# A change to a kernel

A Trainium2 kernel in raw Bass. Each change is traced through the code before it is run; then its result is given, and at the end why.

## The inputs

From the reference program:

~~~python
D_MODEL = 1024
BATCH = 1
SEQ = 256
DEPTH = 2
N_HEADS_A = 8
HEAD_DIM_A = 64
KV_LATENT = 256
IDX_HEADS = 8
IDX_DIM = 64
TOPK_MAX = 256
Q_BLOCK = 128
SSM_D_INNER = 1024
SSM_HEADS = 16
SSM_HEAD_DIM = SSM_D_INNER // SSM_HEADS
SSM_GROUPS = 2
SSM_STATE = 128
SSM_CONV = 4
SSM_CHUNK = 128
SC_WIDTH = D_MODEL
SC_CONV = 3
D_FF = -(-8 * D_MODEL // (3 * 256)) * 256
EPS = 1e-6
A_SIZES = (N_HEADS_A * HEAD_DIM_A, KV_LATENT, IDX_HEADS * IDX_DIM, IDX_DIM, IDX_HEADS)
B_SIZES = (SSM_D_INNER, SSM_D_INNER + 2 * SSM_GROUPS * SSM_STATE, SSM_HEADS)
D_IN_EVEN = sum(A_SIZES) + sum(B_SIZES)
D_OUT_EVEN = N_HEADS_A * HEAD_DIM_A + SSM_D_INNER
DEPTH_2 = 1
NORM_EPS = 1e-6
HG_HEADS = 4
HG_KDIM = 128
HG_VDIM = 128
HG_CHUNK = 64
HG_WIDTH = HG_HEADS * HG_KDIM
ATT_GROUPS = ((128, 1), (512, 4), (2048, 16))
ATT_N_GROUPS = 3
ATT_HEADS_PER_GROUP = 4
ATT_HEAD_DIM = 64
ATT_BLOCK = 128
ATT_WIDTH = ATT_N_GROUPS * ATT_HEADS_PER_GROUP * ATT_HEAD_DIM
PEER_HEADS = 8
def setup_inputs(seed=0):
    out = dict(first_inputs(seed))
    for name, value in second_inputs(seed + 1).items():
        if name != "x":
            out[name + "_2"] = value
    return out
def setup_inputs(seed=0):
    import zlib
    import numpy as np
    out = dict(_drawn_inputs(seed))
    spreads = {}
    factors = {'l0_kv_norm': 4.246,
     'l1_ffn_norm': 2.712,
     'norm1_g_2': 2.761,
     'hg_norm_g_2': 13.186,
     'hg_lb_logits_2': 43.493,
     'q_norm_g_2': 6.319,
     'k_norm_g_2': 25.147,
     'norm2_g_2': 24.288}
    for name, (base, spread) in spreads.items():
        noise = np.random.default_rng([zlib.crc32(name.encode()), seed]).standard_normal(out[name].shape)
        drawn = base * np.exp(spread * noise) if base else spread * noise
        out[name] = __import__('jax').numpy.asarray(drawn.astype(out[name].dtype))
    for name, factor in factors.items():
        out[name] = (out[name] * factor).astype(out[name].dtype)
    return out
~~~

## The kernel

This version passes the check below. Parts that the changes do not touch are left out, as marked.

~~~python
from contextlib import ExitStack
import concourse.bass as bass
import numpy as np
from concourse import mybir
ALU = mybir.AluOpType
ACT = mybir.ActivationFunctionType
AX = mybir.AxisListType
F32 = mybir.dt.float32
F32R = mybir.dt.float32r
U32 = mybir.dt.uint32
P = 128
S = 256
NT = S // P
D = 1024
KC = D // P
FF = 2816
FC = FF // P
EPS = 1e-6
UNIT = 1024
SLOTS = 4
HALF = UNIT // 2
HSLOTS = 4
AHEAD = 2
H_A, DH_A, KV = 8, 64, 256
TOPK = 64
SSM_H, SSM_G, SSM_R, SSM_P = 16, 2, 8, 64
NSMALL = H_A + SSM_H
HEAD_GROUPS = 6
HG_H, HG_C = 4, 64
GROUPS = 3
DILATION = (1, 4, 16)
DH_B = 64
PEER_H, PEER_K, NKEYS = 8, 16, 128
GATED = 56
EARLY = NKEYS - GATED
BUILD_ITERS = 2
BUILD_UNITS = GATED // BUILD_ITERS
PICKED = 32
T = S - PICKED
LANES = P // PICKED
FETCH = 3
GROUPS_OF_4 = T // 4
BUILD_GROUPS = GROUPS_OF_4 // BUILD_ITERS
assert BUILD_UNITS == BUILD_GROUPS
PICK_GROUPS = [7 + 5 * s // 2 for s in range(20)]
PICK_UNITS = [2 + (13 * s) // 5 for s in range(PICKED - 20)] + [37 + (8 * s) // 3 for s in range(PICKED)]
FETCH_UNITS = {PICK_GROUPS[s - FETCH] + 3: s for s in range(FETCH, 20 + FETCH) if PICK_GROUPS[s - FETCH] + 3 < GATED}
STAGED = 3
SPILL_LAG = 5
BACK = 8
BIG = 1e30
MARK = -3e38
VEC = {}
_n = 0
for _name, _w in (("attn_norm", 8), ("ffn0_norm", 8), ("conv_norm", 8), ("ffn1_norm", 8),
                  ("norm1", 8), ("norm2", 8), ("ssm_norm", 8), ("xbc_w", 48), ("xbc_b", 12),
                  ("sc_w", 24), ("hg_norm", 1), ("lb", 8), ("q_norm", 1), ("k_norm", 1), ("final_norm", 8)):
    VEC[_name] = (_n, _n + _w)
    _n += _w
NVEC = _n
ROW = {}
_n = 0
for _name, _w in (("kv_norm", KV), ("A_log", SSM_H), ("dt_bias", SSM_H), ("D", SSM_H)):
    ROW[_name] = (_n, _n + _w)
    _n += _w
NROW = _n
LATE_SCALE = (0, 1, 2, 3, 5, 6)
SUMS_BEFORE = {1: 0, 2: 1, 3: 2, 5: 3, 6: 5}
SCALED_SUMS = (1, 2, 3)
NTH = {0: 0, 1: 1, 2: 2, 3: 3, 6: 4}
class Phase:
    def __init__(self, name, iters, units, first):
        assert iters == 1 or units % SLOTS == 0
        self.name, self.iters, self.units, self.first = name, iters, units, first
def pipeline_phases(name, n, m, up):
    iters = (n - 1) // m
    left = n - iters * m
    return [(f"{name}_head", 1, up), (f"{name}_loop", iters, m * (up + 1)),
            (f"{name}_tail", 1, (left - 1) * (up + 1) + 1)]
def stream_phases():
    out = [("l0_index", 1, 8),
           ("l0_feature", 1, 16),
           ("l0_z", 1, KC),
           ("l0_out", 1, 12)]
    out += pipeline_phases("ffn0", FC, 4, 2)
    out += pipeline_phases("sc", KC, 2, 3)
    out += pipeline_phases("ffn1", FC, 4, 2)
    out += [("l2_token", 1, KC + 2),
            ("l2_mix", 1, 24),
# ... lines 90 to 96 stand in the diff
        phases[name] = Phase(name, iters, units, first)
        first += iters * units
    return phases, first
PHASES, NUNITS = stream_phases()
def loop_turns(n, m, q):
    return len(range(q, n, m))
X_BANKS = (6, 7, 2, 3, 6, 7, 2, 3, 6, 7, 6, 7)
def bank_turns():
    out = []
    def norm(n):
        out.extend((f"hT{n}_{j}", (4, 6, 5, 7)[j], 1) for j in range(4))
    def attention(name, n, logit_banks, at, pt, o):
        for i in range(n + 2):
            if i < n:
                for b in range(logit_banks[i]):
                    out.append((f"{name}_s{i}_{b}", at[i % len(at)] + b, 1))
            if 1 <= i <= n:
                for b in range(logit_banks[i - 1]):
                    out.append((f"{name}_pT{i - 1}_{b}", pt + b, 1))
            if i >= 2:
                out.append((f"{name}_o{i - 2}", o[i % len(o)], 1))
    norm(0)
    out += [("rb0", 7, 1), ("idx0", 0, 1), ("idx1", 1, 1), ("idx2", 2, 1), ("ckv0", 3, 1), ("ckv1", 4, 1)]
    out += [("small", 5, 1), ("q0", 6, 1), ("q1", 7, 1)]
    out += [("il0", 0, 1), ("il1", 1, 1), ("il2", 2, 1), ("il3", 5, 1)]
    out += [("cT", 3, 1), ("KT0", 4, 1), ("KT1", 3, 1), ("il4", 0, 1), ("il5", 1, 1), ("V0", 4, 1), ("V1", 3, 1)]
    for i in range(HEAD_GROUPS):
        out += [(f"dsa_s{i}", 0, 1), (f"dsa_pT{i}", 4, 1)]
    out += [("dsa_o0", 5, 1), ("dsa_o1", 5, 1)]
    out += [(f"xu{u}", X_BANKS[u], 1) for u in range(12)]
    out += [("acs", 1, 1), ("BT", 1, 1), ("cb", 0, 1), ("ab0", 3, 1), ("xsT0", 1, 1), ("xsT2", 2, 1)]
    out += [("ab1", 0, 1), ("ab4", 4, 1), ("ab5", 5, 1)]
    out += [("z_0", 2, 1), ("z_2", 3, 1), ("z_1", 6, 1), ("z_3", 7, 1)]
    out += [("xsT1", 1, 1), ("xsT3", 0, 1), ("ab2", 4, 1), ("ab3", 5, 1), ("st0", 1, 1), ("st1", 0, 1)]
    out += [("yd0", 1, 1), ("oT0", 0, 1), ("ab6", 4, 1), ("ab7", 5, 1), ("yd2", 0, 1), ("yo0", 1, 1)]
    out += [("yd1", 1, 1), ("oT1", 0, 1), ("yd3", 0, 1), ("yo1", 1, 1)]
    out += [("acc0_0", 4, 1), ("acc0_2", 5, 1), ("acc0_1", 2, 1), ("acc0_3", 3, 1)]
    out += [("yT0", 0, 1), ("yT1", 1, 1), ("yT2", 6, 1), ("yT3", 7, 1)]
    for n, name, chunks in ((1, "ffn0", FC), (2, "sc", KC), (3, "ffn1", FC)):
        norm(n)
        out += [(f"rb{n}", 7, 1)]
        out += [(f"acc{n}_{k}", k, 1) for k in range(4)]
        m = 2 if name == "sc" else 4
        if name != "sc":
            for b in range(2):
                out += [(f"{name}_gate{b}", 4 + 2 * b, chunks // 2), (f"{name}_up{b}", 5 + 2 * b, chunks // 2)]
        else:
            out += [(f"{name}_up{q}", 4 + q, loop_turns(chunks, m, q)) for q in range(m)]
            out += [(f"{name}_gate{q}", 6 + q, loop_turns(chunks, 2, q)) for q in range(2)]
    norm(5)
    out += [("rb5", 7, 1)]
    out += [(f"tok_{k}", k, 1) for k in range(4)] + [("tok4", 4, 1), ("tok5", 5, 1)]
    out += [(f"mix{p}", 4 + p, 3) for p in range(4)] + [(f"gates{p}", 4 + p, 4) for p in range(2)]
    out += [("same0", 2, 1), ("same1", 3, 1), ("nssk0", 0, 1), ("nssk1", 1, 1), ("nssk2", 2, 1)]
    out += [("A0", 3, 1), ("A1", 0, 1), ("ksT0", 1, 1), ("ksT1", 2, 1), ("kv0", 3, 1), ("kv1", 0, 1), ("kv2", 1, 1)]
    out += [("ssqq", 2, 1), ("ho0", 7, 1), ("ho1", 7, 1), ("hss0", 7, 1), ("hss1", 7, 1)]
    attention("dil", NT * 4, [1, 2] * 4, (0,), 2, (6,))
    out += [("ybT", 4, 1)]
    for j in range(4):
        out += [(f"bra{j}", j % 2, 1), (f"brb{j}", 2 + j % 2, 1)]
    out += [(f"acc5_{k}", 4 + k, 1) for k in range(4)]
    norm(6)
    out += [("rb6", 2, 1)]
    out += [("pq0", 0, 2), ("pq1", 1, 2)]
    out += [(f"ps{j}", j % 4, 1) for j in range(8)]
    out += [(f"early{q}", 4 + q, EARLY // 4) for q in range(4)]
    out += [("sel0", 0, 1), ("sel1", 1, 1), ("iota", 1, 1)]
    out += [(f"G{q}", (0, 2, 3, 7)[q], GROUPS_OF_4 // 4) for q in range(4)]
    out += [(f"build{q}", 4 + q, loop_turns(GATED, 3, q)) for q in range(3)]
    out += [(f"acc6_{k}", (4, 5, 0, 2, 3, 1, 7, 6)[k], 1) for k in range(8)]
    out += [(f"picked_rows{k}", (4, 0, 5, 2)[k], 1) for k in range(4)]
    return out
ANNOUNCED_ELSEWHERE = ("idx", "ckv", "q0", "q1", "xu", "z_", "acc", "ffn0_", "sc_", "ffn1_", "tok", "mix",
                       "gates", "pq", "early", "build", "iota")
def count_turns():
    used, full, at = [0] * 8, [0] * 8, {}
    for name, bank, iters in bank_turns():
        at[name] = (bank, used[bank], full[bank])
# ... lines 175 to 179 left out
def build(nc, stream, x, vec, row, row2, kv_w, br_w, key_w, u_rows, v_rows, gain_row, spill, out):
# ... lines 181 to 185 left out
    with ctx:
# ... lines 187 to 225 left out
        class Plan:
            def __init__(self, at=0):
                self.at = at
            def take(self, size, split=None, **k):
                v = arena[:, self.at:self.at + size]
                self.at += size
                assert self.at <= ARENA, self.at
# ... lines 233 to 258 left out
        assert a.at <= ARENA - D
# ... lines 260 to 280 left out
        assert b.at <= ARENA - UNIT
# ... lines 282 to 300 left out
        assert c.at <= GATED * T
        G = arena[:, 0:NKEYS * T].rearrange("p (i t) -> p i t", t=T)
        copies = arena[:, NKEYS * T:NKEYS * T + D]
        fetched = arena[:, NKEYS * T + D:NKEYS * T + (1 + FETCH) * D].rearrange("p (b f) -> p b f", b=FETCH)
        assert NKEYS * T + (1 + FETCH) * D <= ARENA
        expert_sum = copies
# ... lines 307 to 310 left out
        pick_rms = rows[:, 4 * PICKED:4 * PICKED + 1]
# ... lines 312 to 336 left out
        def ev(name):
            if name not in events:
                events[name] = sem(name)
            return events[name]
        def number(phase, e, i=0, k=1, more=0):
# ... lines 342 to 346 left out
        def turn_of(phase, e, i=0, more=0):
# ... lines 348 to 350 left out
        def unit_in(phase, e, i=0):
# ... lines 352 to 356 left out
        def unit_used(phase, e, i=0):
# ... lines 358 to 381 left out
        class Chain:
# ... lines 383 to 390 left out
            def leave(self, iters):
                assert self.n - self.start == self.per, (self.n - self.start, self.per)
# ... lines 393 to 422 left out
            return v.rearrange("p (n f) -> p n f", f=head_group(i)[2])
        DIL_WIDTHS = [GROUPS * P * (i % NT + 1) for i in range(NT * 4)]
        block = ctx.enter_context(nc.Block())
        @block.sync
        def _(sp):
            for t in range(NT):
                sp.dma_start(X[:, t, :], x[t * P:(t + 1) * P, :]).then_inc(ev("x_loaded"), 16)
            spill_late = []
            def copy_last_tokens():
                sp.wait_ge(ev("h_scaled"), 4)
                sp.dma_start(fetched[:, 0, :], gain_row.partition_broadcast(P)).then_inc(ev("copies_in"), 16)
                for g in range(LANES):
                    lanes = slice(g * PICKED, (g + 1) * PICKED)
                    sp.dma_start(copies[lanes, :], X[last_tokens, 1, :]).then_inc(ev("copies_in"), 16)
                    sp.dma_start(pick_rms[lanes, :], stat[last_tokens, 7:8]).then_inc(ev("copies_in"), 16)
            def spread_picks():
                sp.wait_ge(ev("pick_index"), 1)
                for g in range(LANES):
                    lanes = slice(g * PICKED, (g + 1) * PICKED)
                    sp.dma_start(pick_index[lanes, :], index_u[last_tokens, lanes]).then_inc(ev("pick_index_in"), 16)
                    sp.dma_start(pick_gate[lanes, :], SEL[last_tokens, 1, 2, lanes]).then_inc(ev("pick_gate_in"), 16)
            def spill_one(n):
                sp.wait_ge(*read_out(f"build{n % 3}", n // 3))
                sp.dma_start(spill[n], stage[:, n % STAGED, :]) \
                    .then_inc(ev(f"spilled{n % STAGED}"), 16)
            def back_one(n):
                sp.dma_start(back[:, n % BACK, :], spill[n]).then_inc(ev(f"back{n % BACK}_in"), 16)
            for p in PHASES.values():
                if p.iters == 1:
                    for e in range(p.units):
                        if p.first + e >= SLOTS:
                            sp.wait_ge(split[slot(p.name, e)], turn_of(p.name, e))
                        sp.dma_start(ring[:, slot(p.name, e), :], stream[p.first + e]) \
                            .then_inc(loaded[slot(p.name, e)], 16)
                    if p.name == "l0_index":
                        sp.dma_start(kvw, kv_w).then_inc(ev("kv_w_loaded"), 16)
                elif p.name == "peer_build":
                    for n in range(GATED):
                        i, e = n // BUILD_UNITS, n % BUILD_UNITS
                        sp.wait_ge(split[slot(p.name, e)], turn_of(p.name, e, i))
                        sp.dma_start(ring[:, slot(p.name, e), :], stream[p.first + n]) \
                            .then_inc(loaded[slot(p.name, e)], 16)
                        if n >= SPILL_LAG:
                            spill_one(n - SPILL_LAG)
                    for n in range(GATED - SPILL_LAG, GATED):
                        spill_late.append(n)
                elif p.name == "peer_rest":
                    for n in range(GATED):
                        i, e = n // 4, n % 4
                        sp.wait_ge(split[slot(p.name, e)], turn_of(p.name, e, i))
                        sp.dma_start(ring[:, slot(p.name, e), :], stream[p.first + n]) \
                            .then_inc(loaded[slot(p.name, e)], 16)
                        if n > SLOTS and n - SLOTS + BACK - 1 < GATED:
                            sp.wait_ge(ev("reweighed"), n - SLOTS)
                            back_one(n - SLOTS + BACK - 1)
                elif p.name == "peer_late":
                    for n in range(EARLY):
                        i, e = n // 4, n % 4
                        sp.wait_ge(split[slot(p.name, e)], turn_of(p.name, e, i))
                        sp.dma_start(ring[:, slot(p.name, e), :], stream[p.first + n]) \
                            .then_inc(loaded[slot(p.name, e)], 16)
                        if spill_late:
                            spill_one(spill_late.pop(0))
                        if n == EARLY - BACK - 2:
                            for b in range(STAGED):
                                sp.wait_ge(ev(f"spilled{b}"), 16 * loop_turns(GATED, STAGED, b))
                            sp.wait_ge(*full("G3", GROUPS_OF_4 // 4 - 1))
                        if EARLY - BACK - 2 <= n < EARLY - 2:
                            back_one(n - (EARLY - BACK - 2))
                else:
                    with sp.Fori(0, p.iters) as i:
                        for e in range(p.units):
                            sp.wait_ge(split[slot(p.name, e)], turn_of(p.name, e, i))
                            sp.dma_start(ring[:, slot(p.name, e), :],
                                         stream[bass.ds(i * p.units + (p.first + e), 1), :, :]
                                         .rearrange("u p f -> p (u f)")).then_inc(loaded[slot(p.name, e)], 16)
                    if p.name == "peer_early0":
                        copy_last_tokens()
                    if p.name == "peer_early1":
                        spread_picks()
            for k in (0, 2, 1, 3):
                t, h = k // 2, k % 2
                sp.wait_ge(*read_out(f"picked_rows{k}"))
                sp.dma_start(out[t * P:(t + 1) * P, h * HALF:(h + 1) * HALF],
                             X[:, t, h * HALF:(h + 1) * HALF]).then_inc(stored, 16)
            sp.wait_ge(stored, 16 * 4)
        @block.gpsimd
        def _(pool):
            chain = Chain(pool, pool_chain)
            chain(nc.gpsimd.memset(ones[:], 1.0))
            nc.gpsimd.affine_select(ident[:], ones[:], [[-1, P]], ALU.is_equal, 0.0, 0, 1) \
                .then_inc(ev("ident_made"), 1)
            pool.dma_start(rows[:], row.partition_broadcast(P)).then_inc(ev("rows_loaded"), 16)
            chain(nc.gpsimd.tensor_scalar(zblk[:], ones[:], 0.0, None, ALU.mult))
            chain(nc.gpsimd.memset(epst[:], EPS))
            chain(nc.gpsimd.memset(eps64[:], DH_B * EPS))
            chain(nc.gpsimd.affine_select(tri, ones[:], [[1, P]], ALU.is_ge, 0.0, 0, -1))
            chain(nc.gpsimd.memset(block64, 0.0))
            chain(nc.gpsimd.memset(block64[0:64, 0:64], 1.0))
            chain(nc.gpsimd.memset(block64[64:128, 64:128], 1.0))
            chain(nc.gpsimd.memset(lower, 0.0))
            chain(nc.gpsimd.memset(lowerm, 0.0))
            chain(nc.gpsimd.affine_select(lower, lower, [[-1, 2 * P]], ALU.is_ge, -BIG, P, 1))
            chain(nc.gpsimd.affine_select(lowerm, lowerm, [[-1, 2 * P]], ALU.is_ge, -BIG, P, 1))
            chain(nc.gpsimd.tensor_scalar(lowerm, lowerm, -BIG, None, ALU.add))
            chain(nc.gpsimd.affine_select(band, lower, [[1, 2 * P]], ALU.is_ge, -BIG, 0, -1))
            nc.gpsimd.iota(iota128[:], [[1, P]], 0, 0,
                           allow_small_or_imprecise_dtypes=True).then_inc(ev("consts_made"), 1)
            def split_unit(phase, e, i=0):
                for k in range(2):
                    hs = half_slot(phase, e, k)
                    pool.wait_ge(*half_rounded(phase, e, i, k))
                    nc.gpsimd.tensor_tensor(w_lo[:, hs, :], ring[:, slot(phase, e), k * HALF:(k + 1) * HALF],
                                            w_hi[:, hs, :].bitcast(F32), ALU.subtract) \
                        .then_inc(split[slot(phase, e)] if k else first_split, 1)
            def fetch(s):
                if s == 0:
                    pool.wait_ge(ev("copies_made"), 1)
                    pool.wait_ge(ev("pick_index_in"), 16 * LANES)
                if s >= FETCH:
                    pool.wait_ge(ev("pick_used"), s - FETCH + 1)
                k = s % PICKED
                nc.gpsimd.indirect_dma_start(fetched[:, s % FETCH, :], None, (u_rows if s < PICKED else v_rows),
                                             bass.IndirectOffsetOnAxis(pick_index[:, k:k + 1], 0)) \
                    .then_inc(ev(f"fetched{s % FETCH}"), 16)
            def make_selector():
                pool.wait_ge(ev("copies_made"), 1)
                chain(nc.gpsimd.memset(selector[:], 0.0))
                into = selector[:, P - PICKED:P]
                for g in range(LANES):
                    chain(nc.gpsimd.tensor_tensor(into, into, ident[:, g * PICKED:(g + 1) * PICKED], ALU.add))
                pool.sem_inc(ev("selector_made"), 1)
            for p in PHASES.values():
                if p.name in ("peer_late", "peer_rest"):
                    continue
                if p.name == "peer_build":
                    begun = 0
                    for n in range(GATED):
                        split_unit(p.name, n % BUILD_UNITS, n // BUILD_UNITS)
                        if n == 1:
                            for s in range(FETCH):
                                fetch(s)
                            begun = FETCH
                        if n in FETCH_UNITS:
                            assert FETCH_UNITS[n] == begun
                            fetch(begun)
                            begun += 1
                    make_selector()
                    for s in range(begun, 2 * PICKED):
                        fetch(s)
                elif p.iters == 1:
                    for e in range(p.units):
                        split_unit(p.name, e)
                        if p.name == "l2_gates" and e == 12:
                            pool.wait_ge(ev("ya_ready"), 1)
                            pool.dma_start(branch_w, br_w).then_inc(ev("branch_loaded"), 16)
# ... lines 579 to 588 left out
        def _(pe):
# ... lines 590 to 1118 left out
            def experts():
# ... lines 1120 to 1140 left out
                for phase, at in (("peer_early0", 0), ("peer_early1", PHASES["peer_early0"].iters)):
# ... lines 1142 to 1159 left out
                for i in range(BUILD_ITERS):
                    for g in range(BUILD_GROUPS):
                        scatter(g, i)
                        c = i * BUILD_UNITS + g
                        pe.wait_ge(*before_turn(f"build{c % 3}", c // 3))
                        feature_apart(bank(f"build{c % 3}"), "peer_build", g, i, n=T)
                def late_unit(n):
                    phase, at = ("peer_late", n) if n < EARLY else ("peer_rest", n - EARLY)
# ... lines 1168 to 1216 left out
        def _(act):
# ... lines 1218 to 1584 left out
            def experts():
# ... lines 1586 to 1608 left out
                before_last = 4 * PHASES["peer_early0"].iters
                for u in range(EARLY):
                    phase, at = ("peer_early0", u) if u < before_last else ("peer_early1", u - before_last)
# ... lines 1612 to 1627 left out
                activated(EARLY - 1)
# ... lines 1629 to 1632 left out
                act.wait_ge(ev("pick_index_in"), 16 * LANES)
                act.wait_ge(ev("pick_gate_in"), 16 * LANES)
                for n in range(GROUPS_OF_4):
# ... lines 1636 to 1640 left out
                    follow("peer_build", g, i)
# ... lines 1642 to 1647 left out
                    act.wait_ge(*unit_used("peer_build", g, i))
# ... lines 1649 to 1652 left out
                def late_half(n, half):
                    if n < NKEYS:
                        phase, at = ("peer_late", n) if n < EARLY else ("peer_rest", n - EARLY)
                        round_unit(phase, at % 4, at // 4, (half,))
                def late_step(n):
                    phase, at = ("peer_late", n) if n < EARLY else ("peer_rest", n - EARLY)
                    nxt = n + 1
                    act.wait_ge(*(unit_used(phase, at % 4 - 1, at // 4) if at else
                                  unit_used("peer_build", BUILD_UNITS - 1, BUILD_ITERS - 1) if n == 0 else
                                  unit_used("peer_late", 3, EARLY // 4 - 1)))
                    if nxt >= EARLY:
                        act.wait_ge(ev("reweighed"), nxt - EARLY + 1)
                    A(A_hi[:, nxt % 2, 0:T], chunk(GATED + nxt if nxt < EARLY else nxt - EARLY),
# ... lines 1666 to 1699 left out
        def _(dve):
# ... lines 1701 to 2158 left out
                    for h in range(HG_H):
                        cols = slice(h * P, (h + 1) * P)
                        ins = V.scalar_tensor_tensor(ST[:, n, cols], ST[:, n - 1, cols],
                                                     lbt[:, 32 + 4 * h + n:33 + 4 * h + n], bank(f"kv{n}")[:, cols],
                                                     ALU.mult, ALU.add)
                    ins.then_inc(*frees(f"kv{n}"))
                dve.wait_ge(*full("ssqq"))
                for t in range(NT):
                    ins = V.tensor_scalar(qn[:, 12 * t:12 * t + 12], bank("ssqq")[:, 12 * t:12 * t + 12],
                                          stat[:, 4 + t:5 + t], None, ALU.mult)
                ins.then_inc(*frees("ssqq"))
                for p in (10, 11):
                    mix_scaled(p)
                dve.wait_ge(ev("q_rms"), 1)
                chain(V.reciprocal(qn[:], qn[:]))
                for t in range(NT):
                    chain(V.tensor_scalar(qn[:, 12 * t:12 * t + 12], qn[:, 12 * t:12 * t + 12],
                                          stat[:, 6 + t:7 + t], None, ALU.mult))
                def parts(i):
                    t, h = i % 2, i // 2
                    w, at = (t + 1) * P, t * GROUPS * P
                    out = [[], []]
                    for g in range(GROUPS):
                        col = t * 12 + 4 * g + h
                        out[g * w // 512].append(((g * w) % 512, g * w, w, qn[:, col:col + 1],
                                                  masks[:, at + g * w:at + (g + 1) * w]))
                    return [segments for segments in out if segments]
                mg = MG.rearrange("p (c t) -> p c t", t=S)
                b2 = lambda n: bank(n)[:].rearrange("p (c t) -> p c t", t=S)
                def recurrent_gated(j):
                    dve.wait_ge(ev("gate_sig"), j + 1)
                    dve.wait_ge(*full(f"bra{j}"))
                    V.tensor_tensor(mg[:, 2 * j:2 * j + 2, :], b2(f"bra{j}"), F2[:, 24 + 2 * j:26 + 2 * j, :],
                                    ALU.mult).then_inc(*frees(f"bra{j}"))
                for i in range(NT * 4 + 2):
                    if i < 8:
                        scaled("l2_gates", i, f"gates{i % 2}", i // 2, 24 + 2 * i).then_inc(*frees(f"gates{i % 2}"))
                    attention_step("dil", i, LG1, DIL_WIDTHS, parts,
                                   lambda i: YB[:, i % 2, (i // 2) * 64:(i // 2 + 1) * 64])
                    if i < 2:
                        dve.wait_ge(*full(f"hss{i}"))
                        V.tensor_scalar(HT[:, i * 512:(i + 1) * 512], bank(f"hss{i}")[:], 1.0 / 128, EPS,
                                        ALU.mult, ALU.add).then_inc(*frees(f"hss{i}"))
                        dve.wait_ge(*read_out(f"hss{i}"))
                        dve.sem_inc(ev("hss_ms"), 1)
                    if i == 1:
                        dve.wait_ge(ev("mix_silu"), 2)
                        chain(V.scalar_tensor_tensor(h4(HG), h4(HG), vcol("hg_norm"), F2[:, 20:24, :], ALU.mult,
                                                     ALU.mult))
                    if i in (2, 3):
                        half = slice((i - 2) * 512, (i - 1) * 512)
                        dve.wait_ge(ev("hss_rms"), 1)
                        chain(V.reciprocal(HT[:, half], HT[:, half]))
                    if i == 4:
                        V.tensor_tensor(YA, HG, HT, ALU.mult).then_inc(ev("ya_ready"), 1)
                    if i == NT * 4:
                        recurrent_gated(0)
                recurrent_gated(1)
                for j in range(4):
                    c2 = slice(2 * j, 2 * j + 2)
                    dve.wait_ge(*full(f"brb{j}"))
                    V.tensor_tensor(F2[:, 32 + 2 * j:34 + 2 * j, :], b2(f"brb{j}"), F2[:, 32 + 2 * j:34 + 2 * j, :],
                                    ALU.mult).then_inc(*frees(f"brb{j}"))
                    dve.wait_ge(*read_out(f"bra{j}"))
                    dve.wait_ge(*read_out(f"brb{j}"))
                    chain(V.tensor_tensor(mg[:, c2, :], mg[:, c2, :], F2[:, 32 + 2 * j:34 + 2 * j, :], ALU.add))
                    chain(V.tensor_copy(h_hi[:, c2, :], mg[:, c2, :]))
                    V.tensor_tensor(h_lo[:, c2, :], mg[:, c2, :], h_hi[:, c2, :].bitcast(F32),
                                    ALU.subtract).then_inc(ev("merged"), 1)
                    if j < 2:
                        recurrent_gated(j + 2)
                add_to_residual(5, "l2_out", 7)
            def experts():
                chain(V.tensor_copy(iota16, iota128[:, 0:16]))
# ... lines 2233 to 2239 stand in the diff
                        V.tensor_tensor(hidden, hidden, chunk(GATED + u), ALU.add).then_inc(ev("early_sum"), 1)
                        emitted.append(u)
                for t in range(NT):
                    for h in range(PEER_H):
                        for k in range(2):
                            dve.wait_ge(*read_out(f"ps{4 * t + 2 * (h // 4) + k}"))
                            s, v = PS[:, t, h, k, :], T16[:, t, h, k, :]
                            at = ((t * PEER_H + h) * 2 + k) * 16
                            idx = I16[:, at:at + 16].bitcast(U32)
                            chain(V.max(v[:, 0:8], s))
                            chain(V.max_index(idx[:, 0:8], v[:, 0:8], s))
                            chain(V.match_replace(PW, v[:, 0:8], s, MARK))
                            chain(V.max(v[:, 8:16], PW))
                            chain(V.max_index(idx[:, 8:16], v[:, 8:16], PW))
                            summed_early(1)
                        chain(V.tensor_tensor(CAND.rearrange("p (i j) -> p i j", i=16),
                                              T16[:, t, h, 0, :].unsqueeze(2).broadcast_to([P, 16, 16]),
                                              T16[:, t, h, 1, :].unsqueeze(1).broadcast_to([P, 16, 16]), ALU.add))
                        v, idx = TS[:, t, h, :], PU[:, t, h * 16:(h + 1) * 16].bitcast(U32)
                        chain(V.max(v[:, 0:8], CAND))
                        chain(V.max_index(idx[:, 0:8], v[:, 0:8], CAND))
                        summed_early(1)
                        chain(V.match_replace(CW, v[:, 0:8], CAND, MARK))
                        chain(V.max(v[:, 8:16], CW))
                        chain(V.max_index(idx[:, 8:16], v[:, 8:16], CW))
                    chain(V.tensor_copy(SEL[:, t, 2, 0:PEER_H], TS[:, t, :, 0]))
                    V.tensor_tensor(TS[:, t, :, :], TS[:, t, :, :],
                                    SEL[:, t, 2, 0:PEER_H].unsqueeze(2).broadcast_to([P, PEER_H, 16]),
                                    ALU.subtract).then_inc(ev("top_diff"), 1)
                    half = slice(t * 256, (t + 1) * 256)
                    chain(V.tensor_copy(IF[:, t, :, :, :].rearrange("p h k c -> p (h k c)"),
                                        I16[:, half].bitcast(U32)))
                    chain(V.tensor_scalar(PU2[:, 0, :].bitcast(U32), PU[:, t, :].bitcast(U32), 4, None,
# ... lines 2273 to 2283 stand in the diff
                            chosen = psum[n % 3][:].rearrange("p (f a) -> p f a", a=16)
                            chain(V.tensor_tensor(chosen, places[:, k, 32 * n:32 * n + 32].unsqueeze(2)
                                                  .broadcast_to([P, 32, 16]),
                                                  iota16.unsqueeze(1).broadcast_to([P, 32, 16]), ALU.is_equal))
                            c4 = chosen.rearrange("p (h c) a -> p h c a", h=2)
                            chain(V.tensor_tensor(c4, c4, IF[:, t, two, k, :].unsqueeze(2)
                                                  .broadcast_to([P, 2, 16, 16]), ALU.mult))
                            chain(V.tensor_reduce(SEL[:, t, k, 32 * n:32 * n + 32], chosen, AX.X, ALU.add))
                            summed_early(1)
                for t in range(NT):
                    dve.wait_ge(ev("top_exp"), t + 1)
                    chain(V.tensor_reduce(PF[:, 0, 0:PEER_H], TS[:, t, :, :], AX.X, ALU.add))
                    chain(V.reciprocal(PF[:, 1, 0:PEER_H], PF[:, 0, 0:PEER_H]))
                    V.tensor_tensor(SEL[:, t, 2, :].rearrange("p (h c) -> p h c", h=PEER_H), TS[:, t, :, :],
                                    PF[:, 1, 0:PEER_H].unsqueeze(2).broadcast_to([P, PEER_H, 16]),
                                    ALU.mult).then_inc(ev("chosen"), 1)
# ... lines 2300 to 2313 stand in the diff
                    if s == 0:
                        dve.wait_ge(ev("copies_made"), 1)
                    if s == PICKED:
                        dve.wait_ge(ev("pick_gelu"), 1)
                        dve.wait_ge(ev("pick_gate_in"), 16 * LANES)
                        chain(V.tensor_tensor(pick_weight, pick_act, pick_gate, ALU.mult))
                    dve.wait_ge(ev(f"fetched{s % FETCH}"), 16 * (s // FETCH + 1))
                    if s < PICKED:
                        ins = V.scalar_tensor_tensor(b, b, 1.0, copies, ALU.mult, ALU.mult,
                                                     accum_out=pick_act[:, k:k + 1])
                    elif s == PICKED:
                        dve.wait_ge(ev("pick_used"), PICKED)
                        ins = V.tensor_scalar(expert_sum, b, pick_weight[:, 0:1], None, ALU.mult)
                    else:
                        dve.wait_ge(ev("pick_used"), s)
                        ins = V.scalar_tensor_tensor(expert_sum, b, pick_weight[:, k:k + 1], expert_sum, ALU.mult,
                                                     ALU.add)
                    ins.then_inc(ev("pick_used"), 1)
                def one_hots(n):
                    if n >= 2:
                        dve.wait_ge(*full(f"G{(n - 2) % 4}", (n - 2) // 4))
                    for k in range(4):
                        tok = 4 * n + k
                        V.tensor_scalar(OH1[:, n % 2, k, :], iota, selT[:, 0, tok:tok + 1],
                                        selT[:, 2, tok:tok + 1], ALU.is_equal, ALU.mult)
                    second = selT[:, 1, 4 * n:4 * n + 4]
                    V.tensor_tensor(OH2[:, n % 2, :, :], iota.unsqueeze(1).broadcast_to([P, 4, P]),
                                    second.unsqueeze(2).broadcast_to([P, 4, P]),
                                    ALU.is_equal).then_inc(ev("one_hot"), 1)
                def weigh(n):
                    name = f"G{n % 4}"
                    dve.wait_ge(*full(name, n // 4))
                    dve.wait_ge(ev("gates_copied"), n + 1)
                    a4 = G[:, GATED:NKEYS, 4 * n:4 * n + 4]
                    V.tensor_tensor(a4, a4, bank(name)[:].rearrange("p (t k) -> p k t", t=4)[:, GATED:NKEYS, :],
                                    ALU.mult).then_inc(*frees(name))
                def summed_build(n):
                    i, g = n // BUILD_GROUPS, n % BUILD_GROUPS
                    dve.wait_ge(*unit_used("peer_build", g, i))
                    dve.wait_ge(ev("build_low"), n + 1)
# ... lines 2354 to 2361 stand in the diff
                    summed_build(n - 2)
                    if n in PICK_GROUPS:
                        pick(PICK_GROUPS.index(n))
                V.memset(mx8[:], 0.0).then_inc(*frees("iota"))
                weigh(GROUPS_OF_4 - 2)
                summed_build(GROUPS_OF_4 - 2)
                weigh(GROUPS_OF_4 - 1)
                for q in range(4):
                    dve.wait_ge(*read_out(f"G{q}", GROUPS_OF_4 // 4 - 1))
                def split_unit(phase, e, i=0, halves=range(2)):
                    for k in halves:
                        hs = half_slot(phase, e, k)
                        dve.wait_ge(*half_rounded(phase, e, i, k))
                        V.tensor_tensor(w_lo[:, hs, :], ring[:, slot(phase, e), k * HALF:(k + 1) * HALF],
                                        w_hi[:, hs, :].bitcast(F32), ALU.subtract) \
                            .then_inc(split[slot(phase, e)] if k else first_split, 1)
                def low(n):
                    dve.wait_ge(ev("late_high"), n + 1)
                    V.tensor_tensor(A_lo[:, n % 2, 0:T], chunk(GATED + n if n < EARLY else n - EARLY),
                                    A_hi[:, n % 2, 0:T].bitcast(F32), ALU.subtract).then_inc(ev("late_act"), 1)
                def reweigh(c):
                    b = back[:, c % BACK, :]
                    dve.wait_ge(ev(f"back{c % BACK}_in"), 16 * (c // BACK + 1))
                    V.tensor_tensor(G[:, c, :], G[:, c, :], b, ALU.mult).then_inc(ev("reweighed"), 1)
                last = PHASES["peer_build"].iters - 1
                for k in range(2):
                    dve.wait_ge(*half_split("peer_build", BUILD_UNITS - 1, last, k))
                split_unit("peer_late", 0)
                low(0)
                summed_build(GROUPS_OF_4 - 1)
                split_unit("peer_late", 1)
                def split_late(n, half):
                    if n < NKEYS:
                        phase, at = ("peer_late", n) if n < EARLY else ("peer_rest", n - EARLY)
                        split_unit(phase, at % 4, at // 4, (half,))
                for n in range(NKEYS):
                    if n + 1 < NKEYS:
                        low(n + 1)
                    if n:
                        split_late(n + 1, 1)
                    if n in (EARLY - 4, EARLY - 3):
                        reweigh(n + 4 - EARLY)
                    if n >= EARLY and n - EARLY + 2 < GATED:
                        reweigh(n - EARLY + 2)
                    if n in PICK_UNITS:
                        pick(20 + PICK_UNITS.index(n))
                    split_late(n + 2, 0)
                for k in range(KC):
                    dve.wait_ge(ev("features_summed"), k + 1)
                    b = bank(f"acc6_{k}")
                    V.tensor_copy(by_feature[:, k, :], b[:, 0:T]).then_inc(ev("features_copied"), 1)
                    dve.wait_ge(ev("features_copied"), k + 1)
                    V.tensor_tensor(by_feature[:, k, :], by_feature[:, k, :], b[:, T:2 * T],
                                    ALU.add).then_inc(*frees(f"acc6_{k}"))
                    dve.wait_ge(*read_out(f"acc6_{k}"))
                    dve.sem_inc(ev("by_feature"), 1)
                for k in (0, 2, 1, 3):
                    t, cols = k // 2, slice(k % 2 * HALF, (k % 2 + 1) * HALF)
                    dve.wait_ge(*full(f"picked_rows{k}"))
                    V.tensor_tensor(X[:, t, cols], X[:, t, cols], bank(f"picked_rows{k}")[:],
                                    ALU.add).then_inc(*frees(f"picked_rows{k}"))
            dve.wait_ge(ev("vecs_loaded"), 16)
            final = vecs[:, VEC["final_norm"][0]:VEC["final_norm"][1]]
            chain(V.tensor_tensor(final, final, vecs[:, VEC["norm1"][0]:VEC["norm1"][1]], ALU.mult))
            norm_late(0, "attn_norm", 1)
            mixer0()
            norm_late(1, "ffn0_norm", 2)
            ffn(1, "ffn0")
            norm_late(2, "conv_norm", 3)
            short_conv()
            norm_late(3, "ffn1_norm", 4)
            ffn(3, "ffn1")
            norm_final(5)
            mixer2()
# ... lines 2436 to 2455 left out
def _layout(a):
# ... lines 2457 to 2484 left out
    assert len(stream) == NUNITS, (len(stream), NUNITS)
# ... lines 2486 to 2510 left out
~~~

## The check

Each version is built for the chip and then run in the instruction-level simulator with its race detector on. The run must end, and the outputs must be finite and agree with the reference within bounds. A version can fail by a data race, a semaphore race, a deadlock, NaN or inf, wrong values, a read of memory that it has not written, or a refusal by the build. The simulator fills memory that was never written with NaN and refuses most reads of bytes that still belong to an earlier tile.

## Change 1, to the kernel above

~~~diff
--- before.py
+++ after.py
@@ -90,7 +90,7 @@
             ("l2_gates", 1, 16),
             ("l2_out", 1, 8),
             ("peer_q", 2, 4)]
-    out += [("peer_early0", EARLY // 4 - 2, 4), ("peer_early1", 2, 4), ("peer_build", BUILD_ITERS, BUILD_UNITS),
+    out += [("peer_early0", EARLY // 4 - 1, 4), ("peer_early1", 1, 4), ("peer_build", BUILD_ITERS, BUILD_UNITS),
             ("peer_late", EARLY // 4, 4), ("peer_rest", GATED // 4, 4)]
     phases, first = {}, 0
     for name, iters, units in out:
@@ -2233,7 +2233,7 @@
                 emitted = []
                 def summed_early(n):
                     for u in range(len(emitted), min(len(emitted) + n, EARLY)):
-                        phase, at = ("peer_early0", 0) if u < EARLY - 8 else ("peer_early1", EARLY - 8)
+                        phase, at = ("peer_early0", 0) if u < EARLY - 4 else ("peer_early1", EARLY - 4)
                         dve.wait_ge(*unit_used(phase, u % 4, (u - at) // 4))
                         dve.wait_ge(ev("early_low"), u + 1)
                         hidden = bank(f"early{u % 4}")[:, 0:T]
@@ -2273,11 +2273,13 @@
                                           ALU.logical_shift_right))
                     chain(V.tensor_scalar(PU2[:, 1, :].bitcast(U32), PU[:, t, :].bitcast(U32), 15, None,
                                           ALU.bitwise_and))
+                    summed_early(1)
                     for n in range(4, 8):
                         dve.wait_ge(*read_out(f"ps{n}"))
                     places = psum[3][:, 0:256].rearrange("p (k f) -> p k f", k=2)
                     chain(V.tensor_copy(places.rearrange("p k f -> p (k f)"),
                                         PU2.rearrange("p k f -> p (k f)").bitcast(U32)))
+                    summed_early(1)
                     for k in range(2):
                         for n in range(4):
                             two = slice(2 * n, 2 * n + 2)
@@ -2300,14 +2302,11 @@
                     dve.wait_ge(ev("chosen"), t + 1)
                 chain(V.scalar_tensor_tensor(index_f, SEL[:, 1, 0, :], float(NKEYS), SEL[:, 1, 1, :], ALU.mult, ALU.add))
                 V.tensor_copy(index_u, index_f).then_inc(ev("pick_index"), 1)
-                summed_early(EARLY - 8 - len(emitted))
+                assert len(emitted) == EARLY - 4
                 for t in range(NT):
                     dve.wait_ge(*read_out(f"sel{t}"))
                 iota = bank("iota")[:, 0:P]
                 chain(V.tensor_copy(iota, iota128[:]))
-                dve.wait_ge(ev("copies_in"), 16 * (1 + 2 * LANES))
-                V.scalar_tensor_tensor(copies, copies, pick_rms, fetched[:, 0, :], ALU.mult,
-                                       ALU.mult).then_inc(ev("copies_made"), 1)
                 def pick(s):
                     b = fetched[:, s % FETCH, :]
                     k = s % PICKED
@@ -2354,8 +2353,13 @@
                     hidden = bank(f"build{n % 3}")[:, 0:T]
                     V.tensor_tensor(hidden, hidden, stage[:, n % STAGED, :], ALU.add).then_inc(ev("build_sum"), 1)
                 one_hots(0)
+                summed_early(1)
                 one_hots(1)
-                summed_early(8)
+                summed_early(1)
+                dve.wait_ge(ev("copies_in"), 16 * (1 + 2 * LANES))
+                V.scalar_tensor_tensor(copies, copies, pick_rms, fetched[:, 0, :], ALU.mult,
+                                       ALU.mult).then_inc(ev("copies_made"), 1)
+                summed_early(2)
                 for n in range(2, GROUPS_OF_4):
                     one_hots(n)
                     weigh(n - 2)
~~~

### Trace

1. The hunks, in order.
   - `stream_phases`: `peer_early0` goes from 16 to 17 iterations (72//4 - 1) and `peer_early1` from 2 iterations to 1, with 4 units each. This touches ring slots and the per-slot semaphores.
   - `summed_early`: the boundary `EARLY - 8` (64) becomes `EARLY - 4` (68), which selects the phase for `unit_used`.
   - Two `summed_early(1)` calls are added per token tile, one after the PU2 shifts and one after the copy into `places` (PSUM bank 3). They add to banks 4 to 7.
   - `summed_early(EARLY - 8 - len(emitted))` becomes an assert of 68. The `copies_in` wait and the multiply that increments `copies_made` leave this point.
   - After `one_hots(0)` and `one_hots(1)`, `summed_early(8)` becomes 1, 1, then the moved copies multiply, then 2.

2. Does the unit total still hold? 17*4 + 1*4 = 72, against 16*4 + 2*4 = 72 before, so NUNITS and every later `first` are unchanged. The constructor's `assert iters == 1 or units % SLOTS == 0` holds for both phases.

3. Does the new assert hold? Each head h emits one call per k (2) plus one after the candidate `max_index`, giving 3; eight heads give 24. The `chosen` loops emit 2*4 = 8, and the new calls add 2. That is 34 per t and 68 for two, equal to `EARLY - 4`. The remaining 1 + 1 + 2 = 4 bring the total to 72.

4. Are the indices in `unit_used` right? Unit 0 gives ("peer_early0", 0, 0); unit 67 gives e=3, i=16, the last of 17 trips; unit 68 gives ("peer_early1", 0, 0); unit 71 gives e=3, i=0. ScalarE's `before_last = 4 * PHASES["peer_early0"].iters` is 68 and agrees. TensorE's loop header also reads `iters`; its body is left out.

5. Do the added sums collide in PSUM? They touch `early{u % 4}` in banks 4 to 7, while `places` is bank 3 and `chosen` is in banks 0 to 2. No new bank is shared at those two points.

6. Can the moved copies multiply lose an order? `copies` and `fetched[:, 0, :]` are filled by `copy_last_tokens` under `copies_in`. The wait for 16 * 9 = 144 moved with the multiply. GpSimd's `fetch(0)`, which overwrites `fetched[:, 0, :]`, still waits for `copies_made` >= 1. That order survives.

7. Which code depends on a phase having one iteration? SyncE dispatches on it: `if p.iters == 1:` comes first, then `peer_build`, `peer_rest`, `peer_late`, and `else:` holds the `sp.Fori` loop. At the end of that `else:` stand `if p.name == "peer_early0": copy_last_tokens()` and `if p.name == "peer_early1": spread_picks()`. With 17 iterations `peer_early0` still reaches the `else:`, so `copies_in` reaches 144. With 1 iteration `peer_early1` takes the first branch, which loads four units and has a special case only for `"l0_index"`. `spread_picks()` is therefore never called.

8. Is there another call of `spread_picks`? The SyncE block is printed whole and has only that one. The function's eight DMAs are the printed writers of `pick_index` and `pick_gate`, and the printed increments of `pick_index_in` and `pick_gate_in`. No hunk adds another. Both semaphores stay at 0, where four transfers each should have brought them to 64.

9. Who waits? ScalarE executes `act.wait_ge(ev("pick_index_in"), 16 * LANES)` (64) before `for n in range(GROUPS_OF_4)`. GpSimd's `fetch(0)`, at n == 1 of `peer_build`, also waits for 64. Both stop for ever. GpSimd then splits no build unit beyond n = 1, so SyncE stalls on `split` for slots that are never freed. VectorE's `weigh(0)` waits for `gates_copied` >= 1; the line incrementing it is left out, but VectorE's first `pick` would in any case wait on a `fetched0` that never comes.

10. Could something fail earlier? GpSimd's branch for `p.iters == 1` calls `split_unit(p.name, e)` for all four units of `peer_early1`, so those units are still split. No read of unwritten `pick_index` can occur, since the indirect DMA sits behind the unmet wait. TensorE's handling of a one-trip phase is left out and carries no weight here.

11. The arithmetic, banks and moved multiply close. The certain fault is the skipped `spread_picks()`: two waits for 64 on a semaphore that nothing increments, on every schedule. The run is expected to hang at the start of the build phase.

Verdict before the run: it deadlocks (chance of passing: 3 in 100).

### Result

The version deadlocked.

~~~text
DeadlockException: Deadlock detected!
simulate(): machine quiescent with 38 timeline(s) still parked — deadlock:
  core 0 I-13685: parked on SemWait { wait: SyncWait { sync_type: semaphore, id: 156, ant_name: Some("pick_index_in"), wait_mode: sem_ge_imm, wait_value: Some(64), wait_reg: None }, receive_overhead_ns: 4 }
  core 0 I-17844: parked on SemWait { wait: SyncWait { sync_type: semaphore, id: 234, ant_name: Some("gates_copied"), wait_mode: sem_ge_imm, wait_value: Some(1), wait_reg: None }, receive_overhead_ns: 7 }
  core 0 I-2233: parked on SemWait { wait: SyncWait { sync_type: semaphore, id: 156, ant_name: Some("pick_index_in"), wait_mode: sem_ge_imm, wait_value: Some(64), wait_reg: None }, receive_overhead_ns: 8 }
  core 0 I-725: parked on SemWait { wait: SyncWait { sync_type: semaphore, id: 123, ant_name: Some("bank4_free"), wait_mode: sem_ge_imm, wait_value: Some(74), wait_reg: None }, receive_overhead_ns: 0 }
  core 0 I-7608: parked on SemWait { wait: SyncWait { sync_type: semaphore, id: 109, ant_name: Some("first_halves_split"), wait_mode: sem_ge_imm, wait_value: Some(349), wait_reg: None }, receive_overhead_ns: 29 }
[cut]
~~~

## Trying a fix

Steps 7 and 9 found this. I-13685 and I-2233 are parked on pick_index_in for 64, which fits ScalarE and GpSimd; I-17844, on gates_copied for 1, fits VectorE in weigh(0). The iteration count 1 made SyncE skip spread_picks(), which must run after peer_early1 in either branch. The message is cut.

~~~diff
--- before.py
+++ after.py
@@ -499,6 +499,6 @@
                     if p.name == "peer_early0":
                         copy_last_tokens()
-                    if p.name == "peer_early1":
-                        spread_picks()
+                if p.name == "peer_early1":
+                    spread_picks()
             for k in (0, 2, 1, 3):
                 t, h = k // 2, k % 2
~~~

The call now follows the phase whichever branch loaded it, so its eight DMAs bring pick_index_in and pick_gate_in to 64 each. Its own wait for pick_index needs only the first 68 sums, whose units SyncE has loaded by then, so no cycle arises. VectorE had already passed the moved multiply and all 72 sums to reach weigh(0). The remaining risk is a race or left-out one-trip code beyond the build's start, hidden by the hang. Chance of passing: 91 in 100.

The patched version passed the check.

The run confirms that the moved `spread_picks()` call lets the run end with correct values and no race; the patched version was not run on a chip. It cures the fault and gives up nothing of the change. "Needs only the first 68 sums" is too narrow: `pick_index` also follows `dve.wait_ge(ev("top_exp"), t + 1)`. `copy_last_tokens()` is still called only in the loop branch and could be moved out likewise.

## Why change 1 failed

The rule comes from the code and the message: a wait for a count that its semaphore has not reached cannot end when nothing in the program increments that semaphore any further. Before the change, two iterations sent `peer_early1` through the `else:`, which protected these lines. The Trainium skill's page on debugging hangs lists unsatisfiable semaphore waits as a cause of hangs, so a chip would hang too (not run).

The trace in hindsight. The deciding step is 7, and steps 8 and 9 carry it to the waits for 64. The recounts hold: 34 sums per token tile and 68 in two, 72 units, 16 * 9 = 144 for `copies_in`, and 4 * 16 = 64.

One detail of step 9 needs correcting. GpSimd splits build units 0 and 1 before it stops, so by the printed order SyncE likely gets through n = 5 and stops in `spill_one(0)`, not on `split`: `build0` is summed only after `weigh(0)`. The verdict does not turn on this. Step 9 also leaves open who increments `gates_copied`; the parked wait for 1 confirms that it did not come.

The doubt in steps 4 and 10 about TensorE's left-out handling of a one-trip phase is eased by the patched version, which keeps the 17 and 1 split and changes SyncE alone. No second fault showed.

To carry over. When a change alters a phase's iteration count to or from 1, follow every `iters == 1` dispatch and list the side work attached to the branch the phase leaves, then check that each semaphore raised there still reaches the count that its waits ask for.
